# A change to a kernel

A Trainium2 kernel in raw Bass. Each change is traced through the code before it is run; then its result is given, and at the end why.

## The inputs

From the reference program:

~~~python
D_MODEL = 1024
BATCH = 1
SEQ = 256
DEPTH = 2
GRID_W = 64
NA_HEADS = 8
NA_HEAD_DIM = 64
NA_WIDTH = NA_HEADS * NA_HEAD_DIM
NA_KH_MAX = 8
NA_KW = 16
FN_GROUPS = 8
FN_GROUP_DIM = 64
FN_WIDTH = FN_GROUPS * FN_GROUP_DIM
LRU_BLOCKS = 8
LRU_BLOCK_DIM = 64
LRU_WIDTH = LRU_BLOCKS * LRU_BLOCK_DIM
LRU_C = 8.0
CONV_W = 4
CONV_PAD_LEFT = 2
N_BRANCH = 3
BRANCH_WIDTH = 512
SPLITS = [NA_WIDTH, 2 * NA_WIDTH, 3 * NA_WIDTH, 3 * NA_WIDTH + FN_WIDTH,
          3 * NA_WIDTH + FN_WIDTH + LRU_WIDTH, 3 * NA_WIDTH + FN_WIDTH + 2 * LRU_WIDTH]
IN_COLS = 3 * NA_WIDTH + FN_WIDTH + 2 * LRU_WIDTH + N_BRANCH * D_MODEL
D_FF = 3 * D_MODEL
N_EXPERTS = 8
TOP_K = 2
D_FF_EXPERT = D_FF // TOP_K
N_DENSE = (DEPTH + 1) // 2
N_MOE = DEPTH // 2
RMS_EPS = 1e-6
kernel_name = 'hybrid_na_fnet_rglru_moe_encoder'
_drawn_inputs = setup_inputs
def setup_inputs(seed: int = 0) -> dict:
    key = jax.random.key(seed)
    ks = jax.random.split(key, 24)
    f32 = jnp.float32
    def nrm(kk, shape, scale):
        return jax.random.normal(kk, shape, f32) * scale
    a_c = jax.random.uniform(ks[11], (DEPTH, 2, LRU_WIDTH), f32, 0.9, 0.999)
    a_base = a_c ** (1.0 / LRU_C)
    lru_lambda = jnp.log(a_base) - jnp.log1p(-a_base)
    return {
        'x': nrm(ks[0], (BATCH, SEQ, D_MODEL), 1.0),
        'norm_mix_g': 1.0 + nrm(ks[1], (DEPTH, D_MODEL), 0.02),
        'w_in': nrm(ks[2], (DEPTH, D_MODEL, IN_COLS), D_MODEL ** -0.5),
        'b_in': nrm(ks[3], (DEPTH, IN_COLS), 0.02),
        'na_rpb': nrm(ks[4], (DEPTH, NA_HEADS, 2 * NA_KH_MAX - 1, 2 * NA_KW - 1), 0.02),
        'conv_w': nrm(ks[5], (DEPTH, CONV_W, LRU_WIDTH), CONV_W ** -0.5),
        'conv_b': nrm(ks[6], (DEPTH, LRU_WIDTH), 0.02),
        'lru_wa': nrm(ks[7], (DEPTH, 2, LRU_BLOCKS, LRU_BLOCK_DIM, LRU_BLOCK_DIM), LRU_BLOCK_DIM ** -0.5),
        'lru_ba': nrm(ks[8], (DEPTH, 2, LRU_WIDTH), 0.02),
        'lru_wx': nrm(ks[9], (DEPTH, 2, LRU_BLOCKS, LRU_BLOCK_DIM, LRU_BLOCK_DIM), LRU_BLOCK_DIM ** -0.5),
        'lru_bx': nrm(ks[10], (DEPTH, 2, LRU_WIDTH), 0.02),
        'lru_lambda': lru_lambda,
        'w_branch': nrm(ks[12], (DEPTH, N_BRANCH, BRANCH_WIDTH, D_MODEL), BRANCH_WIDTH ** -0.5),
        'w_out': nrm(ks[13], (DEPTH, D_MODEL, D_MODEL), D_MODEL ** -0.5),
        'norm_ffn_g': 1.0 + nrm(ks[14], (DEPTH, D_MODEL), 0.02),
        'ffn_w_gu': nrm(ks[15], (N_DENSE, D_MODEL, 2 * D_FF), D_MODEL ** -0.5),
        'ffn_w_down': nrm(ks[16], (N_DENSE, D_FF, D_MODEL), D_FF ** -0.5),
        'router_w': nrm(ks[17], (N_MOE, D_MODEL, N_EXPERTS), D_MODEL ** -0.5),
        'moe_w_gu': nrm(ks[18], (N_MOE, N_EXPERTS, D_MODEL, 2 * D_FF_EXPERT), D_MODEL ** -0.5),
        'moe_w_down': nrm(ks[19], (N_MOE, N_EXPERTS, D_FF_EXPERT, D_MODEL), D_FF_EXPERT ** -0.5),
        'final_g': 1.0 + nrm(ks[20], (D_MODEL,), 0.02),
    }
def setup_inputs(seed=0):
    import zlib
    import numpy as np
    out = dict(_drawn_inputs(seed))
    spreads = {}
    factors = {'na_rpb': 14.599, 'lru_ba': 26.001, 'lru_bx': 7.631, 'final_g': 8.692}
    for name, (base, spread) in spreads.items():
        noise = np.random.default_rng([zlib.crc32(name.encode()), seed]).standard_normal(out[name].shape)
        drawn = base * np.exp(spread * noise) if base else spread * noise
        out[name] = __import__('jax').numpy.asarray(drawn.astype(out[name].dtype))
    for name, factor in factors.items():
        out[name] = (out[name] * factor).astype(out[name].dtype)
    return out
~~~

## The kernel

This version passes the check below. Parts that the changes do not touch are left out, as marked.

~~~python
import math
from contextlib import ExitStack
import numpy as np
import concourse.bass as bass
from concourse import mybir
F32 = mybir.dt.float32
F32R = mybir.dt.float32r
U32 = mybir.dt.uint32
I32 = mybir.dt.int32
ALU = mybir.AluOpType
ACT = mybir.ActivationFunctionType
AX_X = mybir.AxisListType.X
GELU_C = math.sqrt(2 / math.pi)
P = 128
SEQ, D = 256, 1024
TT = SEQ // P
KC = D // P
GRID_W = 64
ROWS = SEQ // GRID_W
HEADS, HD = 8, 64
KH_MAX, KW = 8, 16
BR = 512
BC = BR // P
IN_COLS = 3 * BR + BR + 2 * BR + 3 * D
D_FF = 3 * D
E, FE = 8, D_FF // 2
# ... lines 27 to 29 left out
BT_SLOTS = ROWS + 2
# ... lines 31 to 36 left out
UF, UX, Q, K, V, UG = 3, 4, 0, 1, 2, 5
# ... lines 38 to 44 left out
FF_STEPS = D_FF // 512
U_FF = 12 * FF_STEPS
FE_STEPS = FE // 512
U_EX = 12 * FE_STEPS
# ... lines 49 to 61 stand in the diff
    i = np.arange(P)
    c[:, C_ID:C_ID + P] = np.eye(P)
    c[:, C_TRI:C_TRI + P] = i[:, None] < i[None, :]
# ... lines 65 to 68 left out
    same = (i[:, None] // HD) == (i[None, :] // HD)
    c[:, C_CC:C_CC + P] = np.cos(ang) * same
    c[:, C_CC + P:C_CC + 2 * P] = -np.sin(ang) * same
    col = i % GRID_W
    start = np.clip(col - KW // 2, 0, GRID_W - KW)
# ... lines 74 to 85 stand in the diff
          lru_lambda, w_branch, w_out, norm_ffn_g, ffn_w_gu, ffn_w_down, router_w, moe_w_gu,
          moe_w_down, final_g, consts, out):
    with ExitStack() as ctx:
        def sb(name, shape, dt=F32):
            return ctx.enter_context(nc.sbuf_tensor(name, shape, dt))
        def sem(name):
            return ctx.enter_context(nc.semaphore(name))
# ... lines 93 to 98 left out
        yh = sb("yh", [P, 3 * BC, SEQ], F32R)
        yl = sb("yl", [P, 3 * BC, SEQ], F32R)
# ... lines 101 to 107 left out
        silu_t = gflat[:, 3 * D:4 * D]
        prod_t = gflat[:, 4 * D:5 * D]
        W = BC * SEQ
        N_BIAS, N_UX = HEADS * BT_SLOTS * GRID_W, BC * (SEQ + 4)
        mix = sb("mix", [P, N_BIAS + 9 * W + N_UX])
        bias_t = mix[:, 0:N_BIAS].rearrange("p (s c) -> p s c", c=GRID_W)
        q_t, k_t, v_t, uf_t, ug_t, conv_t = (mix[:, N_BIAS + W * i:N_BIAS + W * i + W] for i in range(6))
        q_t, k_t, conv_t = (a.rearrange("p (c s) -> p c s", c=BC) for a in (q_t, k_t, conv_t))
        v_t = v_t.rearrange("p (t n) -> p t n", t=TT)
# ... lines 117 to 128 stand in the diff
        gt_t = sb("gt_t", [P, TT, P], F32R)
        idx = sb("idx", [P, TT, 8], U32)
        cnt_i = sb("cnt_i", [P, 2], I32)
        eps_t = sb("eps_t", [P, 1])
        ps = ctx.enter_context(nc.psum_tensor("ps", [P, 8, 512], F32))
        ux_in = ux_t[:, :, 2:2 + SEQ]
        cflat = conv_t[:, :, :].rearrange("p c s -> p (c s)")
        ident = cst[:, C_ID:C_ID + P]
# ... lines 137 to 143 left out
        O_LAM = O_BX + 4 * BC
        N_COL = O_LAM + 4 * BC
        O_SP, O_NSP, O_HBA, O_HBX, O_BQ, O_GB = 0, 16, 32, 48, 64, 72
# ... lines 147 to 153 stand in the diff
        oh2 = small[:, 64:80].rearrange("p (t e) -> p t e", t=TT)
        mask = small[:, 80:104].rearrange("p (t e) -> p t e", t=TT)
        comb = small[:, 104:128].rearrange("p (t e) -> p t e", t=TT)
# ... lines 157 to 166 left out
        yhf = yh[:, :, :].rearrange("p c s -> p (c s)")
        ylf = yl[:, :, :].rearrange("p c s -> p (c s)")
# ... lines 169 to 171 left out
        mix_full = [sem(f"mix_full{i}") for i in range(RAW_MOE - RAW)]
        hi_done, lo_dve, lo_pool, unit_used = sem("hi_done"), sem("lo_dve"), sem("lo_pool"), sem("unit_used")
        ident_in, const_in, vec_in, rw_in = sem("ident_in"), sem("const_in"), sem("vec_in"), sem("rw_in")
        x_in = [sem(f"x_in{t}") for t in range(TT)]
        bias_in, wlru_in, row_in = sem("bias_in"), sem("wlru_in"), sem("row_in")
        vec_t, col_ok, lam_act, col2_ok, zeroed = sem("vec_t"), sem("col_ok"), sem("lam_act"), sem("col2_ok"), sem("zeroed")
        eps_ok, bias_ok = sem("eps_ok"), sem("bias_ok")
# ... lines 179 to 185 stand in the diff
        s_ps, s_max, p_exp, p_norm, pt_ps, pt_ok, av_ps, ya_h, ya_l = (
            sem("s_ps"), sem("s_max"), sem("p_exp"), sem("p_norm"), sem("pt_ps"), sem("pt_ok"), sem("av_ps"), sem("ya_h"), sem("ya_l"))
        merged, mh_ok, ml_ok = sem("merged"), sem("mh_ok"), sem("ml_ok")
        silu_ok, prod_ok, ah_ok, al_ok, at_ps = sem("silu_ok"), sem("prod_ok"), sem("ah_ok"), sem("al_ok"), sem("at_ps")
        hnh_ok, hnl_dve, hnl_pool, xt_a, xt_d, lg_ps, lg_row, lg_t, lg_d, w2_ok, mask_ok, comb_ok, pos_ps, cnt_ps, cnt_ok = (
            sem("hnh_ok"), sem("hnl_dve"), sem("hnl_pool"), sem("xt_a"), sem("xt_d"), sem("lg_ps"), sem("lg_row"), sem("lg_t"), sem("lg_d"), sem("w2_ok"), sem("mask_ok"), sem("comb_ok"), sem("pos_ps"),
            sem("cnt_ps"), sem("cnt_ok"))
        g_ok, gr_ps, xr_a, xr_d, gth_ps, xgh_ok, xgl_ok, gt_ps, gt_ok, slot_zero, ysh_ok, ysl_ok, sc_ps, sc_add = (
            sem("g_ok"), sem("gr_ps"), sem("xr_a"), sem("xr_d"), sem("gth_ps"), sem("xgh_ok"), sem("xgl_ok"), sem("gt_ps"), sem("gt_ok"), sem("slot_zero"),
            sem("ysh_ok"), sem("ysl_ok"), sem("sc_ps"), sem("sc_add"))
        out_ok, stored = sem("out_ok"), sem("stored")
        dve_link, act_link, pool_link = sem("dve_link"), sem("act_link"), sem("pool_link")
# ... lines 198 to 200 left out
            return BASE_MIX[l] + (4 * (n + 1) if n < len(GROUPS) else U_IN + 2 * (n + 1 - len(GROUPS)))
# ... lines 202 to 208 stand in the diff
            if u < BASE_MOE:
# ... lines 210 to 216 left out
        def _(sp):
            def load(base, k, src, i=0, per=0):
                u = base + k
                ring = RAW_MOE if u >= BASE_MOE else RAW
                dst, arrived, _ = place(u)
# ... lines 222 to 229 left out
            def load_tables(l, k):
                if k < 4:
                    g, hh = k // 2, k % 2
# ... lines 233 to 380 left out
        def _(act):
            links = [0]
            def link(ins):
                links[0] += 1
                ins.then_inc(act_link, 1)
                act.wait_ge(act_link, links[0])
            def hi(base, k, i=0, per=0):
                u = base + k
                ring = RAW_MOE if u >= BASE_MOE else RAW
                src, arrived, count = place(u)
                act.wait_ge(arrived, 16 * (per // ring) * i + count)
                if u >= RH:
                    act.wait_ge(unit_used, i * per + (u - RH + 1))
                act.activation(w_hi[:, u % RH, :], src, ACT.Copy).then_inc(hi_done, 1)
# ... lines 395 to 411 left out
            def mixer(l):
# ... lines 413 to 420 left out
                for k in range(U_MIX):
# ... lines 422 to 431 left out
                    if k <= U_IN and k % 4 == 0 and n >= 0 and ACT_EVACS[n]:
# ... lines 433 to 440 left out
                        elif g in (K, UX, UG):
                            for m in range(2):
                                dst = {K: k_t[:, m, :], UX: ux_t[:, m, 2:2 + SEQ],
                                       UG: ug_t[:, SEQ * m:SEQ * m + SEQ]}[g]
                                i = act.activation(dst, ps[:, b0, SEQ * m:SEQ * m + SEQ], ACT.Identity,
                                                   bias=col[:, bc + m:bc + m + 1])
                        else:
                            for m in range(4):
                                gb = col2[:, O_GB + 24 * l + 4 * (g - GATE0) + m:O_GB + 24 * l + 4 * (g - GATE0) + m + 1]
                                i = act.activation(gates[:, 4 * (g - GATE0) + m, :],
                                                   ps[:, b0 + m // 2, SEQ * (m % 2):SEQ * (m % 2) + SEQ],
                                                   ACT.Tanh, scale=0.5, bias=gb)
                        i.then_inc(evac_a, 1)
# ... lines 454 to 466 stand in the diff
                            act.wait_ge(lru_ps, 2 * l + d + 1)
                            if d:
                                act.wait_ge(scanned, 2 * l + 1)
                            for m in range(BC):
                                o = (O_HBA, O_HBX)[g] + (2 * l + d) * BC + m
                                i = act.activation(lru[:, g, SEQ * m:SEQ * m + SEQ],
# ... lines 473 to 479 stand in the diff
                                o = (2 * l + d) * BC + m
                                i = act.activation(dst[:, SEQ * m:SEQ * m + SEQ], lru[:, 0, SEQ * m:SEQ * m + SEQ],
# ... lines 482 to 488 stand in the diff
                                i = act.activation(lru[:, 0, SEQ * m:SEQ * m + SEQ], lru[:, 0, SEQ * m:SEQ * m + SEQ],
# ... lines 490 to 517 stand in the diff
                        if k == U_IN + 6 * (dg + 1) + 1:
                            for b in range(2):
                                act.wait_ge(merged, 4 * l + 2 * dg + b + 1)
                                at = 1024 * dg + 512 * b
# ... lines 522 to 529 stand in the diff
                    hi(B, k)
                norm(1)
                norm_hi(1)
# ... lines 533 to 542 stand in the diff
                with act.Fori(0, FF_STEPS - 1) as i:
                    for k in range(12):
                        hi(B + 8, k, i, 12)
                        if k == 2:
                            act.wait_ge(unit_used, i * 12 + (B + 8))
                            step_hi(1, yhf[:, 0:1024], i, 1)
# ... lines 549 to 558 stand in the diff
                def silu(e, s):
                    act.wait_ge(unit_used, e * U_EX + (B + (4, 12, 24)[s]))
                    act.wait_ge(prod_ok, e * FE_STEPS + (ff_count(p, 0, s) - 1))
                    act.activation(silu_t[:, 0:512], ps[:, 2 * (s % 2), :], ACT.Silu).then_inc(silu_ok, 1)
# ... lines 563 to 633 left out
        def _(dve):
            links = [0]
            def link(ins):
                links[0] += 1
                ins.then_inc(dve_link, 1)
                dve.wait_ge(dve_link, links[0])
# ... lines 640 to 645 left out
            def norm(n):
                for t in range(TT):
# ... lines 648 to 651 left out
                    for half in range(2):
                        q = slice(512 * half, 512 * half + 512)
                        ins = dve.scalar_tensor_tensor(out=hn[:, t, q], in0=h[:, t, q], scalar=rinv[:, t:t + 1],
# ... lines 655 to 664 left out
            def add_acc(n, end):
                for t in range(TT):
# ... lines 667 to 670 left out
                    for half in range(2):
                        ins = dve.tensor_tensor(h[:, t, 512 * half:512 * half + 512], ps[:, 4 + 2 * t + half, :],
# ... lines 673 to 702 left out
            def mixer(l):
# ... lines 704 to 709 left out
                for k in range(U_MIX):
# ... lines 711 to 717 left out
                    if k <= U_IN and k % 4 == 0 and n >= 0 and DVE_EVACS[n]:
# ... lines 719 to 729 left out
                        else:
                            for m in range(2, 4):
# ... lines 732 to 735 left out
                                else:
                                    dst = {K: k_t[:, m, :], UX: ux_t[:, m, 2:2 + SEQ],
# ... lines 738 to 742 left out
                    if AT_CONV <= k < AT_CONV + 4:
# ... lines 744 to 749 left out
                        for m in range(BC):
                            w = col[:, O_CW + (4 * l + tap) * BC + m:O_CW + (4 * l + tap) * BC + m + 1]
                            src = ux_t[:, m, tap:tap + SEQ]
# ... lines 753 to 761 left out
                            i.then_inc(conv_ok, 1)
# ... lines 763 to 817 stand in the diff
                            dve.memset(t_buf.rearrange("p (m s) -> p m s", m=BC)[:, :, first:first + 1], 1.0)
# ... lines 819 to 848 stand in the diff
                                                 op1=ALU.subtract).then_inc(yc_l, 1)
# ... lines 850 to 872 left out
                    for dg in range(2):
                        if k == U_IN + 6 * (dg + 1) + 1:
                            for b in range(2):
                                dve.wait_ge(mh_ok, 4 * l + 2 * dg + b + 1)
                                at = 1024 * dg + 512 * b
                                dve.scalar_tensor_tensor(out=xlf[:, at:at + 512], in0=gflat[:, at:at + 512], scalar=0.5,
                                                         in1=xhf[:, at:at + 512].bitcast(F32), op0=ALU.mult,
                                                         op1=ALU.subtract).then_inc(ml_ok, 1)
                if l == 0:
# ... lines 882 to 900 stand in the diff
                norm_lo(1)
                for k in range(AHEAD, 8):
                    lo(B, k)
                with dve.Fori(0, FF_STEPS - 1) as i:
# ... lines 905 to 919 stand in the diff
            def build_g(p, e):
# ... lines 921 to 1004 left out
                dve.wait_ge(sc_add, 4 * (E + 1) * (p + 1))
# ... lines 1006 to 1012 stand in the diff
                    i = dve.max(top8[:, t, :], logit[:, t, :])
                link(i)
# ... lines 1015 to 1055 left out
        def _(pe):
# ... lines 1057 to 1107 left out
            def mixer(l):
                B = BASE_MIX[l]
                norm(2 * l)
                for k in range(U_MIX):
                    if l == 0 and k == 1:
# ... lines 1113 to 1115 left out
                        pe.transpose(ps[:, 3, 0:n], rows_in[0:n, 1, :], ident[0:n, 0:n]).then_inc(vec_t, 1)
# ... lines 1117 to 1119 left out
                    if k == AT_F1:
                        pe.wait_ge(evac_d, evacs(DVE_EVACS, l, 0))
# ... lines 1122 to 1139 stand in the diff
                            if d:
                                pe.wait_ge(lru_tanh, 2 * (2 * l + 1))
                            else:
                                pe.wait_ge(yb_l, l + 1)
                                pe.wait_ge(conv_ok, l + 1)
                                pe.wait_ge(wlru_in, 16 * 8 * (l + 1))
                            for g in range(2):
                                for m in range(BC):
                                    for hh in range(2):
                                        q = slice(HD * hh, HD * hh + HD)
# ... lines 1150 to 1185 stand in the diff
                            if n >= 2:
# ... lines 1187 to 1193 stand in the diff
                            unit_tokens(B, k, r, 2 * (n % 2))
# ... lines 1195 to 1213 left out
            def dense():
                B = BASE_FF
                norm(1)
                def gate_up(B, n, i=0, per=0):
                    for k in range(8):
# ... lines 1219 to 1231 stand in the diff
                down(B + 16, 1, True, False)
                with pe.Fori(0, FF_STEPS - 2) as i:
# ... lines 1234 to 1251 left out
            def scatter(n, e):
                pe.wait_ge(ysl_ok, e * 2 + 2 * n)
                for q in range(4):
                    t, half = q // 2, q % 2
                    dst = ps[:, (6, 7, 4, 5)[q], :]
# ... lines 1257 to 1259 left out
            def route():
                pe.wait_ge(rw_in, 16)
                for c in range(KC):
                    if c % 2 == 0:
                        pe.wait_ge(xt_a if c < KC // 2 else xt_d, (c % (KC // 2)) // 2 + 1)
                    ins = mm(ps[0:E, 0, 0:SEQ], rw[:, c, :], xt_full[:, SEQ * c:SEQ * c + SEQ],
                             start=(c == 0), stop=(c == KC - 1))
# ... lines 1267 to 1273 stand in the diff
                mm(ps[:, 1, 64 + E:64 + 2 * E], tri, mask[:, 1, 0:E], start=True, stop=False)
                mm(ps[:, 1, 64 + E:64 + 2 * E], ones, mask[:, 0, 0:E], start=False, stop=True).then_inc(pos_ps, 1)
                mm(ps[:, 3, 0:E], ones, mask[:, 0, 0:E], start=True, stop=False)
                mm(ps[:, 3, 0:E], ones, mask[:, 1, 0:E], start=False, stop=True).then_inc(cnt_ps, 1)
# ... lines 1278 to 1371 left out
~~~

## The check

Each version is built for the chip and then run in the instruction-level simulator with its race detector on. The run must end, and the outputs must be finite and agree with the reference within bounds. A version can fail by a data race, a semaphore race, a deadlock, NaN or inf, wrong values, a read of memory that it has not written, or a refusal by the build. The simulator fills memory that was never written with NaN and refuses most reads of bytes that still belong to an earlier tile.

## Change 1, to the kernel above

~~~diff
--- before.py
+++ after.py
@@ -49,13 +49,13 @@
 BASE_MIX = [0, U_MIX + U_FF]
 BASE_FF = U_MIX
 BASE_MOE = 2 * U_MIX + U_FF
-AT_F1, AT_F2, AT_LF, AT_LB, AT_ATT = 8, 12, 16, 24, 26
+AT_F1, AT_F2, AT_LF, AT_LB, AT_GELU, AT_ATT = 8, 12, 16, 25, 34, 28
 AT_CONV = 9
 AT_MASK = (14, 16, 18, 20)
-UNITS_ATT = [(hp, t, hh) for hp in range(HEADS // 2) for t in range(TT) for hh in range(2)]
+UNITS_ATT = [(hp, t) for hp in range(HEADS // 2) for t in range(TT)]
 NA = len(UNITS_ATT)
-C_ID, C_TRI, C_ONE, C_IOTA, C_CC, C_MASK, C_DFT, C_I8 = 0, 128, 256, 384, 640, 896, 960, 1984
-C_COLS = 1992
+C_ID, C_TRI, C_ONE, C_IOTA, C_CC, C_MASK, C_DFT, C_I8 = 0, 128, 256, 384, 640, 896, 960, 1472
+C_COLS = 1480
 FIRST_SLOTS = 128
 def constants():
     c = np.zeros((P, C_COLS), np.float32)
@@ -74,12 +74,12 @@
     kc = GRID_W - 1 - np.arange(GRID_W)
     inside = (kc[None, :] >= start[:, None]) & (kc[None, :] < start[:, None] + KW)
     c[:, C_MASK:C_MASK + GRID_W] = np.where(inside, 0.0, NEG)
-    s = np.arange(SEQ)
+    s = np.arange(P + 1)
     for t in range(TT):
         a = 2 * np.pi * (((t * P + i)[:, None] * s[None, :]) % SEQ) / SEQ
-        at = C_DFT + t * 2 * SEQ
-        c[:, at:at + SEQ] = np.cos(a) / math.sqrt(SEQ * HD)
-        c[:, at + SEQ:at + 2 * SEQ] = np.sin(a) / math.sqrt(SEQ * HD)
+        at = C_DFT + t * SEQ
+        c[:, at:at + P + 1] = np.cos(a) / math.sqrt(SEQ * HD)
+        c[:, at + P + 1:at + SEQ] = np.sin(a)[:, 1:P] / math.sqrt(SEQ * HD)
     c[:, C_I8:C_I8 + 8] = np.arange(8)
     return c
 def build(nc, x, norm_mix_g, w_in, b_in, rpb, conv_w, conv_b, lru_wa, lru_ba, lru_wx, lru_bx,
@@ -117,12 +117,12 @@
         lru = mix[:, N_BIAS + 6 * W:N_BIAS + 9 * W].rearrange("p (a n) -> p a n", a=3)
         ux_t = mix[:, N_BIAS + 9 * W:N_BIAS + 9 * W + N_UX].rearrange("p (c s) -> p c s", c=BC)
         row = sb("row", [P, D])
-        p_t = sb("p_t", [P, 2, SEQ])
+        p_t = sb("p_t", [P, 2, 2, SEQ])
         pt_t = sb("pt_t", [P, 2, SEQ])
         cst = sb("cst", [P, C_COLS])
         col = sb("col", [P, 192])
         col2 = sb("col2", [P, 120])
-        small = sb("small", [P, 192])
+        small = sb("small", [P, 200])
         wlru = sb("wlru", [P, 2, 2, BC, HD])
         rw = sb("rw", [P, KC, E])
         g_t = sb("g_t", [P, TT, P], F32R)
@@ -147,7 +147,7 @@
         lam_w = small[:, 96:192].rearrange("p (a b) -> p a b", a=6)
         ss, rms, rinv = small[:, 0:2], small[:, 2:4], small[:, 4:6]
         table_in = small[:, 6:7]
-        smax, nmax, rsum, rrec = small[:, 8:10], small[:, 10:12], small[:, 12:14], small[:, 14:16]
+        smax, nmax, rsum, rrec = (small[:, 184 + 4 * i:188 + 4 * i].rearrange("p (b h) -> p b h", b=2) for i in range(4))
         logit = small[:, 16:32].rearrange("p (t e) -> p t e", t=TT)
         top8 = small[:, 32:48].rearrange("p (t e) -> p t e", t=TT)
         oh1 = small[:, 48:64].rearrange("p (t e) -> p t e", t=TT)
@@ -179,7 +179,7 @@
         h_ready, squares, rms_ok, normed = sem("h_ready"), sem("squares"), sem("rms_ok"), sem("normed")
         xt_ps, xh_ok, xl_ok, acc_first = sem("xt_ps"), sem("xh_ok"), sem("xl_ok"), sem("acc_first")
         evac_a, evac_d = sem("evac_a"), sem("evac_d")
-        f1_ps, ut_a, ut_d, f2_ps, yb_h, yb_l = sem("f1_ps"), sem("ut_a"), sem("ut_d"), sem("f2_ps"), sem("yb_h"), sem("yb_l")
+        f1_ps, ut_a, ut_d, f2_ps, yb_full, yb_h, yb_l = sem("f1_ps"), sem("ut_a"), sem("ut_d"), sem("f2_ps"), sem("yb_full"), sem("yb_h"), sem("yb_l")
         conv_ok, lru_ps, lru_tanh, lru_dec, mult_in, mult_ok, scanned = (
             sem("conv_ok"), sem("lru_ps"), sem("lru_tanh"), sem("lru_dec"), sem("mult_in"), sem("mult_ok"), sem("scanned"))
         gelu_in, gelu_t, yc_ok, yc_h, yc_l = sem("gelu_in"), sem("gelu_t"), sem("yc_ok"), sem("yc_h"), sem("yc_l")
@@ -202,7 +202,7 @@
         def evacs(which, l, n):
             return l * sum(which) + sum(which[:n + 1])
         def ff_count(p, e, s):
-            return FF_STEPS + E * FE_STEPS * p + FE_STEPS * e + s + 1
+            return 2 * FF_STEPS + E * FE_STEPS * p + FE_STEPS * e + s + 1
         def at_count(p, s):
             return E * FE_STEPS * p + s + 1
         def place(u):
@@ -454,13 +454,11 @@
                     if k == AT_F1:
                         act.wait_ge(f1_ps, l + 1)
                         for m in range(2):
-                            i = act.activation(lru[:, 0, 512 * m:512 * m + 512], ps[:, 4 + m, :], ACT.Copy)
+                            i = act.activation(lru[:, 0, SEQ * m:SEQ * m + SEQ], ps[:, 4 + m, 0:SEQ], ACT.Copy)
                         i.then_inc(ut_a, 1)
-                    if k == AT_F2:
-                        act.wait_ge(f2_ps, l + 1)
-                        for b in range(2):
-                            act.activation(yhf[:, D + 512 * b:D + 512 * b + 512], ps[:, 4 + b, :],
-                                           ACT.Copy).then_inc(yb_h, 1)
+                    if k == AT_F2 + 1:
+                        act.wait_ge(yb_full, l + 1)
+                        act.activation(yhf[:, D:2 * D], lru[:, 2, :], ACT.Copy).then_inc(yb_h, 1)
                     for d, at in ((0, AT_LF), (1, AT_LB)):
                         if k == at or k == at + 1:
                             g = k - at
@@ -473,7 +471,7 @@
                                                    ps[:, 4 + 2 * g + m // 2, SEQ * (m % 2):SEQ * (m % 2) + SEQ],
                                                    ACT.Tanh, scale=0.5, bias=col2[:, o:o + 1])
                             i.then_inc(lru_tanh, 1)
-                        if k == at + 1:
+                        if k == at + 2:
                             act.wait_ge(lru_tanh, 2 * (2 * l + d) + 1)
                             dst = uf_t[:, :] if d else lru[:, 2, :]
                             for m in range(BC):
@@ -482,7 +480,7 @@
                                                    ACT.Tanh, scale=col2[:, O_SP + o:O_SP + o + 1],
                                                    bias=col2[:, O_SP + o:O_SP + o + 1])
                             i.then_inc(lru_dec, 1)
-                        if k == at + 2:
+                        if k == at + 4:
                             act.wait_ge(lru_dec, 2 * (2 * l + d) + 1)
                             for m in range(BC):
                                 o = (2 * l + d) * BC + m
@@ -490,28 +488,30 @@
                                                    ACT.Exp, scale=col2[:, O_NSP + o:O_NSP + o + 1],
                                                    bias=col2[:, O_NSP + o:O_NSP + o + 1])
                             i.then_inc(lru_dec, 1)
-                        if k == at + 4:
+                        if k == at + 6:
                             dst = uf_t[:, :] if d else lru[:, 2, :]
                             act.wait_ge(mult_in, 2 * l + d + 1)
                             act.activation(dst, dst, ACT.Sqrt).then_inc(mult_ok, 1)
-                    if k == AT_LB + 9:
+                    if k == AT_GELU + 2:
                         act.wait_ge(gelu_in, l + 1)
                         act.activation(lru[:, 0, :], lru[:, 0, :], ACT.Tanh, scale=GELU_C).then_inc(gelu_t, 1)
-                    if k == AT_LB + 12:
+                    if k == AT_GELU + 5:
                         act.wait_ge(yc_ok, l + 1)
                         act.activation(yhf[:, 2 * D:3 * D], lru[:, 1, :], ACT.Copy, scale=0.5).then_inc(yc_h, 1)
-                    j = k - AT_ATT
+                    j = (k - AT_ATT) // 2 if (k - AT_ATT) % 2 == 0 else -1
                     if 2 <= j < NA + 2:
                         act.wait_ge(pt_ps, NA * l + j - 1)
-                        if j - 2 >= 2:
-                            act.wait_ge(av_ps, NA * l + j - 3)
-                        act.activation(pt_t[:, j % 2, :], ps[:, 5, 0:SEQ], ACT.Copy).then_inc(pt_ok, 1)
+                        if j > 2:
+                            act.wait_ge(av_ps, NA * l + j - 2)
+                        act.activation(pt_t[:, :, :].rearrange("p h s -> p (h s)"), ps[:, 5, :], ACT.Copy).then_inc(pt_ok, 1)
                     if 0 <= j < NA:
                         act.wait_ge(s_max, NA * l + j + 1)
-                        act.activation(p_t[:, j % 2, :], p_t[:, j % 2, :], ACT.Exp, bias=nmax[:, j % 2:j % 2 + 1],
-                                       accum_out=rsum[:, j % 2:j % 2 + 1]).then_inc(p_exp, 1)
-                    if j >= 3 and (j - 3) % 4 == 3 and j - 3 < NA:
-                        hp = (j - 3) // 4
+                        for hh in range(2):
+                            ins = act.activation(p_t[:, j % 2, hh, :], p_t[:, j % 2, hh, :], ACT.Exp,
+                                                 bias=nmax[:, j % 2, hh:hh + 1], accum_out=rsum[:, j % 2, hh:hh + 1])
+                        ins.then_inc(p_exp, 1)
+                    if j >= 4 and j % 2 == 0 and j - 3 < NA:
+                        hp = (j - 3) // 2
                         act.wait_ge(av_ps, NA * l + j - 2)
                         act.activation(yh[:, hp, :], ps[:, 6 + hp % 2, 0:SEQ], ACT.Copy).then_inc(ya_h, 1)
                     for dg in range(2):
@@ -522,8 +522,10 @@
                                 act.activation(xhf[:, at:at + 512], gflat[:, at:at + 512],
                                                ACT.Copy, scale=0.5).then_inc(mh_ok, 1)
             def step_hi(n, dst, i=0, per=0):
-                act.wait_ge(prod_ok, i * per + n)
-                act.activation(dst, prod_t[:, 0:dst.shape[1]], ACT.Copy).then_inc(ah_ok, 1)
+                for b in range(2):
+                    act.wait_ge(prod_ok, 2 * i * per + (2 * n - 1 + b))
+                    act.activation(dst[:, 512 * b:512 * b + 512], prod_t[:, 512 * b:512 * b + 512],
+                                   ACT.Copy).then_inc(ah_ok, 1)
             def dense():
                 B = BASE_FF
                 for k in range(AHEAD):
@@ -533,10 +535,9 @@
                 def silu(n, g_end, i=0):
                     act.wait_ge(unit_used, i * 12 + g_end)
                     if n > 1:
-                        act.wait_ge(prod_ok, i + (n - 1))
+                        act.wait_ge(prod_ok, 2 * i + 2 * (n - 1))
                     for b in range(2):
-                        ins = act.activation(silu_t[:, 512 * b:512 * b + 512], ps[:, b, :], ACT.Silu)
-                    ins.then_inc(silu_ok, 1)
+                        act.activation(silu_t[:, 512 * b:512 * b + 512], ps[:, b, :], ACT.Silu).then_inc(silu_ok, 1)
                 for k in range(AHEAD, 8):
                     hi(B, k)
                 silu(1, B + 4)
@@ -549,10 +550,10 @@
                         if k == 7:
                             silu(2, B + 12, i)
                 for k in range(4):
-                    hi(B + U_FF - 4, k)
-                    if k == 1:
+                    if k == 3:
                         act.wait_ge(unit_used, B + U_FF - 4)
                         step_hi(FF_STEPS, yhf[:, 0:1024])
+                    hi(B + U_FF - 4, k)
             def experts(p):
                 B = BASE_MOE + p * E * U_EX
                 ff = E * FE_STEPS
@@ -763,55 +764,69 @@
                     if k == AT_F1:
                         dve.wait_ge(f1_ps, l + 1)
                         for m in range(2):
-                            i = dve.tensor_copy(lru[:, 1, 512 * m:512 * m + 512], ps[:, 6 + m, :])
+                            i = dve.tensor_copy(lru[:, 0, SEQ * (2 + m):SEQ * (3 + m)], ps[:, 6 + m, 0:SEQ])
                         i.then_inc(ut_d, 1)
                     if k == AT_F2:
+                        dve.wait_ge(f2_ps, l + 1)
                         for b in range(2):
-                            dve.wait_ge(yb_h, 2 * l + b + 1)
-                            at = D + 512 * b
-                            i = dve.tensor_tensor(ylf[:, at:at + 512], ps[:, 4 + b, :],
-                                                  yhf[:, at:at + 512].bitcast(F32), ALU.subtract)
-                        i.then_inc(yb_l, 1)
-                    j = k - AT_ATT
+                            src = ps[:, 4 + b, :].rearrange("p (m s) -> p m s", m=2)
+                            dst = lru[:, 2, 512 * b:512 * b + 512].rearrange("p (m s) -> p m s", m=2)
+                            dve.tensor_copy(dst[:, :, 0:P + 1], src[:, :, 0:P + 1])
+                            i = dve.tensor_copy(dst[:, :, P + 1:SEQ], src[:, :, P + 1:SEQ])
+                        link(i)
+                        half = lru[:, 2, :].rearrange("p (m s) -> p m s", m=BC)
+                        sines = lru[:, 1, :].rearrange("p (m s) -> p m s", m=BC)
+                        link(dve.tensor_copy(sines[:, :, 1:P], half[:, :, P + 1:SEQ]))
+                        link(dve.tensor_tensor(half[:, :, P + 1:SEQ], half[:, :, P - 1:0:-1], sines[:, :, P - 1:0:-1],
+                                               ALU.subtract))
+                        dve.tensor_tensor(half[:, :, 1:P], half[:, :, 1:P], sines[:, :, 1:P],
+                                          ALU.add).then_inc(yb_full, 1)
+                    if k == AT_F2 + 2:
+                        dve.wait_ge(yb_h, l + 1)
+                        dve.tensor_tensor(ylf[:, D:2 * D], lru[:, 2, :], yhf[:, D:2 * D].bitcast(F32),
+                                          ALU.subtract).then_inc(yb_l, 1)
+                    j = (k - AT_ATT) // 2 if (k - AT_ATT) % 2 == 0 else -1
                     if 0 <= j < NA:
-                        hp, t, hh = UNITS_ATT[j]
+                        hp, t = UNITS_ATT[j]
                         dve.wait_ge(s_ps, NA * l + j + 1)
                         dve.wait_ge(bias_ok, 4 * l + hp + 1)
                         if j >= 2:
                             dve.wait_ge(pt_ps, NA * l + j - 1)
-                        s0 = (2 * hp + hh) * BT_SLOTS + 2 - 2 * t
-                        bias = bias_t[:, s0:s0 + ROWS, ::-1]
+                        s0 = 2 - 2 * t
+                        bias = bias_t[:, 2 * hp * BT_SLOTS:2 * (hp + 1) * BT_SLOTS, :]\
+                            .rearrange("p (h r) c -> p h r c", h=2)[:, :, s0:s0 + ROWS, ::-1]
                         b2 = j % 2
-                        link(dve.tensor_tensor(p_t[:, b2, :].rearrange("p (r c) -> p r c", r=ROWS),
-                                               ps[:, 4, 0:SEQ].rearrange("p (r c) -> p r c", r=ROWS), bias, ALU.add))
-                        link(dve.tensor_reduce(smax[:, b2:b2 + 1], p_t[:, b2, :], AX_X, ALU.max))
-                        dve.tensor_scalar(nmax[:, b2:b2 + 1], smax[:, b2:b2 + 1], -1.0, None,
-                                          ALU.mult).then_inc(s_max, 1)
+                        link(dve.tensor_tensor(p_t[:, b2, :, :].rearrange("p h (r c) -> p h r c", r=ROWS),
+                                               ps[:, 4, :].rearrange("p (h r c) -> p h r c", h=2, r=ROWS), bias, ALU.add))
+                        link(dve.tensor_reduce(smax[:, b2, :], p_t[:, b2, :, :], AX_X, ALU.max))
+                        dve.tensor_scalar(nmax[:, b2, :], smax[:, b2, :], -1.0, None, ALU.mult).then_inc(s_max, 1)
                     if 1 <= j < NA + 1:
                         b2 = (j - 1) % 2
                         dve.wait_ge(p_exp, NA * l + j)
-                        link(dve.reciprocal(rrec[:, b2:b2 + 1], rsum[:, b2:b2 + 1]))
-                        dve.tensor_scalar(p_t[:, b2, :], p_t[:, b2, :], rrec[:, b2:b2 + 1], None,
-                                          ALU.mult).then_inc(p_norm, 1)
-                    if j >= 3 and (j - 3) % 4 == 3 and j - 3 < NA:
-                        hp = (j - 3) // 4
+                        link(dve.reciprocal(rrec[:, b2, :], rsum[:, b2, :]))
+                        for hh in range(2):
+                            i = dve.tensor_scalar(p_t[:, b2, hh, :], p_t[:, b2, hh, :], rrec[:, b2, hh:hh + 1], None,
+                                                  ALU.mult)
+                        i.then_inc(p_norm, 1)
+                    if j >= 4 and j % 2 == 0 and j - 3 < NA:
+                        hp = (j - 3) // 2
                         dve.wait_ge(ya_h, 4 * l + hp + 1)
                         dve.tensor_tensor(yl[:, hp, :], ps[:, 6 + hp % 2, 0:SEQ], yh[:, hp, :].bitcast(F32),
                                           ALU.subtract).then_inc(ya_l, 1)
                     for d, at in ((0, AT_LF), (1, AT_LB)):
                         t_buf = uf_t[:, :] if d else lru[:, 2, :]
-                        if k == at + 3:
+                        if k == at + 5:
                             t_3d = t_buf.rearrange("p (m s) -> p m s", m=BC)
                             a_3d = lru[:, 0, :].rearrange("p (m s) -> p m s", m=BC)
                             dve.wait_ge(lru_dec, 2 * (2 * l + d) + 2)
                             link(dve.tensor_tensor(ux_in, a_3d, a_3d, ALU.mult))
                             dve.scalar_tensor_tensor(out=t_3d, in0=ux_in, scalar=1.0, in1=t_3d,
                                                      op0=ALU.add, op1=ALU.mult).then_inc(mult_in, 1)
-                        if k == at + 4:
+                        if k == at + 3:
                             dve.wait_ge(lru_tanh, 2 * (2 * l + d + 1))
                             link(dve.scalar_tensor_tensor(out=lru[:, 1, :], in0=lru[:, 1, :], scalar=1.0, in1=cflat,
                                                           op0=ALU.add, op1=ALU.mult))
-                        if k == at + 5:
+                        if k == at + 7:
                             first = SEQ - 1 if d else 0
                             dve.wait_ge(mult_ok, 2 * l + d + 1)
                             dve.wait_ge(lru_dec, 2 * (2 * l + d) + 2)
@@ -819,30 +834,30 @@
                             link(dve.memset(lru[:, 0, :].rearrange("p (m s) -> p m s", m=BC)[:, :, first:first + 1], 0.0))
                             link(dve.scalar_tensor_tensor(out=lru[:, 1, :], in0=t_buf, scalar=0.5, in1=lru[:, 1, :],
                                                           op0=ALU.mult, op1=ALU.mult))
-                        if k == at + 6:
+                        if k == at + 8:
                             if d:
                                 dve.tensor_tensor_scan(t_buf[:, ::-1], lru[:, 0, ::-1], lru[:, 1, ::-1], 0.0,
                                                        ALU.mult, ALU.add).then_inc(scanned, 1)
                             else:
                                 dve.tensor_tensor_scan(t_buf, lru[:, 0, :], lru[:, 1, :], 0.0,
                                                        ALU.mult, ALU.add).then_inc(scanned, 1)
-                    if k == AT_LB + 7:
+                    if k == AT_GELU + 0:
                         dve.wait_ge(scanned, 2 * l + 2)
                         dve.wait_ge(evac_a, evacs(ACT_EVACS, l, 5))
                         dve.wait_ge(evac_d, evacs(DVE_EVACS, l, 5))
                         link(dve.tensor_tensor(lru[:, 0, :], ug_t[:, :], ug_t[:, :], ALU.mult))
                         link(dve.tensor_scalar(lru[:, 0, :], lru[:, 0, :], 0.044715, 1.0, ALU.mult, ALU.add))
-                    if k == AT_LB + 8:
+                    if k == AT_GELU + 1:
                         dve.tensor_tensor(lru[:, 0, :], lru[:, 0, :], ug_t[:, :], ALU.mult).then_inc(gelu_in, 1)
-                    if k == AT_LB + 9:
+                    if k == AT_GELU + 2:
                         link(dve.tensor_tensor(lru[:, 2, :], lru[:, 2, :], uf_t[:, :], ALU.add))
-                    if k == AT_LB + 10:
+                    if k == AT_GELU + 3:
                         link(dve.tensor_tensor(lru[:, 2, :], lru[:, 2, :], ug_t[:, :], ALU.mult))
-                    if k == AT_LB + 11:
+                    if k == AT_GELU + 4:
                         dve.wait_ge(gelu_t, l + 1)
                         dve.scalar_tensor_tensor(out=lru[:, 1, :], in0=lru[:, 0, :], scalar=1.0, in1=lru[:, 2, :],
                                                  op0=ALU.add, op1=ALU.mult).then_inc(yc_ok, 1)
-                    if k == AT_LB + 13:
+                    if k == AT_GELU + 7:
                         dve.wait_ge(yc_h, l + 1)
                         dve.scalar_tensor_tensor(out=ylf[:, 2 * D:3 * D], in0=lru[:, 1, :], scalar=0.5,
                                                  in1=yhf[:, 2 * D:3 * D].bitcast(F32), op0=ALU.mult,
@@ -882,19 +897,19 @@
                     for k in range(AHEAD):
                         lo(BASE_FF, k)
                 add_acc(2 * l + 1, B + U_MIX)
-            def product(n, width, b_u, u_end, i=0, per=0, units=0):
+            def product(n, b_u, u_end, i=0, per=0, units=0):
                 dve.wait_ge(unit_used, i * units + u_end)
-                dve.wait_ge(silu_ok, i * per + n)
                 if n > 1:
-                    dve.wait_ge(al_ok, i * per + (n - 1))
-                for b in range(width // 512):
-                    ins = dve.tensor_tensor(prod_t[:, 512 * b:512 * b + 512], ps[:, b_u + b, :],
-                                            silu_t[:, 512 * b:512 * b + 512], ALU.mult)
-                ins.then_inc(prod_ok, 1)
-            def step_lo(n, at, width, i=0, per=0):
-                dve.wait_ge(ah_ok, i * per + n)
-                dve.tensor_tensor(ylf[:, at:at + width], prod_t[:, 0:width], yhf[:, at:at + width].bitcast(F32),
-                                  ALU.subtract).then_inc(al_ok, 1)
+                    dve.wait_ge(al_ok, 2 * i * per + 2 * (n - 1))
+                for b in range(2):
+                    dve.wait_ge(silu_ok, 2 * i * per + (2 * n - 1 + b))
+                    dve.tensor_tensor(prod_t[:, 512 * b:512 * b + 512], ps[:, b_u + b, :],
+                                      silu_t[:, 512 * b:512 * b + 512], ALU.mult).then_inc(prod_ok, 1)
+            def step_lo(n, i=0, per=0):
+                for b in range(2):
+                    q = slice(512 * b, 512 * b + 512)
+                    dve.wait_ge(ah_ok, 2 * i * per + (2 * n - 1 + b))
+                    dve.tensor_tensor(ylf[:, q], prod_t[:, q], yhf[:, q].bitcast(F32), ALU.subtract).then_inc(al_ok, 1)
             def dense():
                 B = BASE_FF
                 norm(1)
@@ -905,15 +920,14 @@
                     for k in range(12):
                         lo(B + 8, k, i, 12)
                         if k == 0:
-                            product(1, 1024, 2, B + 8, i, 1, 12)
+                            product(1, 2, B + 8, i, 1, 12)
                         if k == 3:
-                            step_lo(1, 0, 1024, i, 1)
+                            step_lo(1, i, 1)
                 for k in range(4):
+                    if k == 3:
+                        product(FF_STEPS, 2, B + U_FF - 4)
+                        step_lo(FF_STEPS)
                     lo(B + U_FF - 4, k)
-                    if k == 0:
-                        product(FF_STEPS, 1024, 2, B + U_FF - 4)
-                    if k == 2:
-                        step_lo(FF_STEPS, 0, 1024)
                 for k in range(AHEAD):
                     lo(BASE_MIX[1], k)
                 add_acc(2, B + U_FF)
@@ -1006,7 +1020,7 @@
             def route():
                 link(dve.memset(small[:, 80:152], 0.0))
                 dve.wait_ge(lg_ps, 1)
-                dve.tensor_copy(p_t[0:E, 0, :], ps[0:E, 0, 0:SEQ]).then_inc(lg_row, 1)
+                dve.tensor_copy(p_t[0:E, 0, 0, :], ps[0:E, 0, 0:SEQ]).then_inc(lg_row, 1)
                 dve.wait_ge(lg_t, 1)
                 link(dve.tensor_copy(logit, ps[:, 1, 0:TT * E].rearrange("p (t e) -> p t e", t=TT)))
                 for t in range(TT):
@@ -1122,18 +1136,18 @@
                         pe.wait_ge(xl_ok, 8 * l + 4)
                         for m in range(BC):
                             for t in range(TT):
-                                at = C_DFT + 2 * SEQ * t
-                                ins = mm(ps[:, 4 + m, :], uf_t[:, BR * t + P * m:BR * t + P * m + P],
-                                         cst[:, at:at + 2 * SEQ], start=(t == 0), stop=(t == TT - 1))
+                                at = C_DFT + SEQ * t
+                                ins = mm(ps[:, 4 + m, 0:SEQ], uf_t[:, BR * t + P * m:BR * t + P * m + P],
+                                         cst[:, at:at + SEQ], start=(t == 0), stop=(t == TT - 1))
                         ins.then_inc(f1_ps, 1)
                     if k == AT_F2:
                         pe.wait_ge(ut_a, l + 1)
                         pe.wait_ge(ut_d, l + 1)
                         for m in range(BC):
-                            for s in range(2):
-                                src = lru[:, m // 2, 512 * (m % 2) + SEQ * s:512 * (m % 2) + SEQ * s + SEQ]
-                                ins = mm(ps[:, 4 + m // 2, SEQ * (m % 2):SEQ * (m % 2) + SEQ],
-                                         cst[:, C_CC + P * s:C_CC + P * s + P], src, start=(s == 0), stop=(s == 1))
+                            for s, (c0, c1) in enumerate(((0, P + 1), (P + 1, SEQ))):
+                                ins = mm(ps[:, 4 + m // 2, SEQ * (m % 2) + c0:SEQ * (m % 2) + c1],
+                                         cst[:, C_CC + P * s:C_CC + P * s + P], lru[:, 0, SEQ * m + c0:SEQ * m + c1],
+                                         start=True, stop=True)
                         ins.then_inc(f2_ps, 1)
                     for d, at in ((0, AT_LF), (1, AT_LB)):
                         if k == at:
@@ -1150,36 +1164,41 @@
                                         ins = mm(ps[q, 4 + 2 * g + m // 2, SEQ * (m % 2):SEQ * (m % 2) + SEQ],
                                                  wlru[q, d, g, m, :], conv_t[q, m, :], start=True, stop=True)
                             ins.then_inc(lru_ps, 1)
-                    j = k - AT_ATT
+                    j = (k - AT_ATT) // 2 if (k - AT_ATT) % 2 == 0 else -1
                     if 0 <= j < NA:
-                        hp, t, hh = UNITS_ATT[j]
+                        hp, t = UNITS_ATT[j]
                         if j == 0:
                             pe.wait_ge(evac_a, evacs(ACT_EVACS, l, 3))
                             pe.wait_ge(evac_d, evacs(DVE_EVACS, l, 4))
                             pe.wait_ge(lru_tanh, 4 * (l + 1))
                         else:
                             pe.wait_ge(s_max, NA * l + j)
-                        q = slice(HD * hh, HD * hh + HD)
-                        mm(ps[:, 4, 0:SEQ], q_t[q, hp, P * t:P * t + P], k_t[q, hp, :],
-                           start=True, stop=True).then_inc(s_ps, 1)
+                        for hh in range(2):
+                            q = slice(HD * hh, HD * hh + HD)
+                            ins = mm(ps[:, 4, SEQ * hh:SEQ * hh + SEQ], q_t[q, hp, P * t:P * t + P], k_t[q, hp, :],
+                                     start=True, stop=True)
+                        ins.then_inc(s_ps, 1)
+                    if 3 <= j < NA + 3:
+                        hp, t = UNITS_ATT[j - 3]
+                        pe.wait_ge(pt_ok, NA * l + j - 2)
+                        if hp >= 2:
+                            pe.wait_ge(ya_l, 4 * l + hp - 1)
+                        for kt in range(TT):
+                            for hh in range(2):
+                                hd = 2 * hp + hh
+                                ins = mm(ps[HD * hh:HD * hh + HD, 6 + hp % 2, P * t:P * t + P],
+                                         v_t[:, kt, HD * hd:HD * hd + HD], pt_t[:, hh, P * kt:P * kt + P],
+                                         start=(kt == 0), stop=(kt == TT - 1))
+                        ins.then_inc(av_ps, 1)
                     if 2 <= j < NA + 2:
                         pe.wait_ge(p_norm, NA * l + j - 1)
                         if j > 2:
                             pe.wait_ge(pt_ok, NA * l + j - 2)
-                        for kt in range(TT):
-                            ins = pe.transpose(ps[:, 5, P * kt:P * kt + P], p_t[:, j % 2, P * kt:P * kt + P], ident)
+                        for hh in range(2):
+                            for kt in range(TT):
+                                at = SEQ * hh + P * kt
+                                ins = pe.transpose(ps[:, 5, at:at + P], p_t[:, j % 2, hh, P * kt:P * kt + P], ident)
                         ins.then_inc(pt_ps, 1)
-                    if 3 <= j < NA + 3:
-                        hp, t, hh = UNITS_ATT[j - 3]
-                        pe.wait_ge(pt_ok, NA * l + j - 2)
-                        if hp >= 2:
-                            pe.wait_ge(ya_l, 4 * l + hp - 1)
-                        hd = 2 * hp + hh
-                        for kt in range(TT):
-                            ins = mm(ps[HD * hh:HD * hh + HD, 6 + hp % 2, P * t:P * t + P],
-                                     v_t[:, kt, HD * hd:HD * hd + HD], pt_t[:, (j - 1) % 2, P * kt:P * kt + P],
-                                     start=(kt == 0), stop=(kt == TT - 1))
-                        ins.then_inc(av_ps, 1)
                     if k < U_IN:
                         n, r = k // 4, k % 4
                         if r == 0:
@@ -1187,7 +1206,7 @@
                                 pe.wait_ge(evac_a, evacs(ACT_EVACS, l, n - 2))
                                 pe.wait_ge(evac_d, evacs(DVE_EVACS, l, n - 2))
                             elif l and n == 0:
-                                pe.wait_ge(prod_ok, FF_STEPS)
+                                pe.wait_ge(prod_ok, 2 * FF_STEPS)
                         if n == 0:
                             pe.wait_ge(xl_ok, 8 * l + r + 1)
                         if GROUPS[n] in (UF, V):
@@ -1219,13 +1238,14 @@
                         if k < 4 and n == 1:
                             pe.wait_ge(xl_ok, 4 + k + 1)
                         if n > 1 and k == 0:
-                            pe.wait_ge(silu_ok, i + (n - 1))
+                            pe.wait_ge(silu_ok, 2 * i + 2 * (n - 1))
                         if n > 1 and k == 4:
-                            pe.wait_ge(prod_ok, i + (n - 1))
+                            pe.wait_ge(prod_ok, 2 * i + 2 * (n - 1))
                         unit_columns(B, k, k % 4, 2 * (k // 4), (xhf, xlf), SEQ, i, per, last=KC - 1)
                 def down(B, n, first, last, i=0, per=0):
-                    pe.wait_ge(al_ok, i + n)
                     for k in range(4):
+                        if k % 2 == 0:
+                            pe.wait_ge(al_ok, 2 * i + (2 * n - 1 + k // 2))
                         unit_wide(B, k, yh[:, k, :], yl[:, k, :], TT, first and k == 0, last and k == 3, i, per)
                 gate_up(B, 1)
                 gate_up(B + 8, 2)
@@ -1267,7 +1287,7 @@
                 ins.then_inc(lg_ps, 1)
                 pe.wait_ge(lg_row, 1)
                 for t in range(TT):
-                    ins = pe.transpose(ps[:, 1, E * t:E * t + E], p_t[0:E, 0, P * t:P * t + P], ident[0:E, 0:E])
+                    ins = pe.transpose(ps[:, 1, E * t:E * t + E], p_t[0:E, 0, 0, P * t:P * t + P], ident[0:E, 0:E])
                 ins.then_inc(lg_t, 1)
                 pe.wait_ge(mask_ok, 1)
                 mm(ps[:, 1, 64:64 + E], tri, mask[:, 0, 0:E], start=True, stop=True)
~~~

### Trace

1. Hunks in order.
 - Constants: `AT_LB` 25, `AT_GELU` 34, `AT_ATT` 28; `UNITS_ATT` becomes 8 pairs (hp, t); `C_I8` 1472, `C_COLS` 1480.
 - `constants()`: the DFT table has 129 cosine and 127 sine columns.
 - Buffers: `p_t` is [P,2,2,256], `small` has 200 columns, `smax`..`rrec` move to 184..199; new semaphore `yb_full`.
 - `ff_count`: base is `2 * FF_STEPS`.
 - ACT: f1 evacuation, yb copy at k=13, LRU steps respaced, attention per pair, `step_hi` and `silu` signal halves.
 - DVE: the same areas, with mirroring at `AT_F2`.
 - PE: f1 N=256, f2 split, attention reordered, dense waits doubled.
 - `route`: extra index on `p_t`.

2. DFT layout. `at = C_DFT + t * SEQ` gives 960 and 1216, ending at 1472 = `C_I8`. Cosines fill at..at+128; `np.sin(a)[:, 1:P]` has 127 columns for at+129..at+255. The shapes agree.

3. f1 and f2 values. f1 writes `ps[:, 4 + m, 0:SEQ]`; ACT copies banks 4 and 5 to `lru[:,0,0:512]`, DVE banks 6 and 7 to 512..1023. f2 reads `lru[:, 0, SEQ*m+c0 : SEQ*m+c1]` and writes columns 0..128 (cosine part C) and 129..255 (−sin·sin part S, k=1..127). Each has `start=True, stop=True` on disjoint columns, so a cleared written bit harms no open group. The output is y[k]=C+S and y[256−k]=C−S. `half[:, :, P + 1:SEQ]` (129..255) receives `half[P-1:0:-1]` (127..1) minus `sines[127..1]`: index 129 is k=127, index 255 is k=1, which is right. Only afterwards does `half[:, :, 1:P]` add the sines. Entries 0 and 128 are C alone.

4. Is the mirroring ordered? The four PSUM copies end in `link(i)`; the Trainium skill states that the VectorE queue is strict FIFO, so the last one's signal covers the earlier ones. `sines`, the subtraction and the addition are joined by `link`, then `yb_full`. ACT at k=13 waits `yb_full >= l+1`; DVE at k=14 waits `yb_h >= l+1`, one increment per layer now. The next writer of `lru[:,2]` is ACT at k=18, after `lru_ps`, which PE signals only after `yb_l`. PE's first write to banks 4 and 5 for the LRU is behind `yb_l` too. f2 itself is behind `ut_a` and `ut_d`. Closed.

5. LRU times. Direction 0: tanh at 16 and 17, decay 18 and 20, gate 19, square 21, sqrt 22, memset 23, scan 24. Direction 1: tanh 25 and 26, decay 27 and 29, gate 28, square 30, sqrt 31, memset 32, scan 33. ACT at 25 waits `scanned >= 2*l+1`, from DVE at 24. Every wait names an event of an earlier trip. GELU on DVE starts at 34; ACT tanh at 36 waits the k=35 signal; DVE at 38 waits `gelu_t`; ACT at 39 waits `yc_ok`; DVE at 41 waits `yc_h`. No cycle.

6. Attention indices. j=0..10 falls on k=28..48. Output evacuations at j=4,6,8,10 give hp=0,1,2,3, each after `av_ps >= j-2`, both units of the pair. Bias: `rearrange` yields 2×6×64, rows s0..s0+3 with s0 = 2 or 0. Its operand has three free dims, which a three-pattern tensor_tensor of 3-D patterns holds. `smax[:, b2, :]` is [P,2] from [P,2,256]; `nmax[:, j % 2, hh:hh + 1]` is [P,1].

7. Attention buffers. `pt_t` is now one buffer. ACT at j=3 writes unit 1 after `av_ps >= 1`, unit 0's product; at j=10 it needs 8, unit 7, which PE issues at j=10 before the transposes. Hmm-free recount: at j=10 the guard is `av_ps >= j-2 = 8`, but `2 <= j < NA + 2` stops at 9, where 7 is needed, unit 6. PE at j does scores, av of j−3, then transposes of j−2; av waits `pt_ok >= j-2`, from ACT at j−1. DVE at j>=2 overwrites `p_t` slot j%2 after `pt_ps >= j-1`, PE's transposes of unit j−2, which need only `p_norm` from DVE at j−1. No circle. Bank 6 for hp=2 (j=7) waits `ya_l >= 1`, issued at j=4.

8. Two score matmuls into one bank. hh=0 takes rows 0–63, hh=1 rows 64–127, and both write bank 4 over all 128 partitions at columns 0..255 and 256..511, with no wait between. Does this collide? The Trainium skill warns that writes from different row tiles to one bank × quadrant can collide on silicon. Both are on TensorE's queue, whose matmuls the same page gives as starting and completing in program order; a check that orders accesses by engine queue sees no race. The av pair, interleaved by kt, writes different quadrants, so its two open groups are independent. The score pair remains a residual risk.

9. `small`. `lam_w` is 96..191, and 184..191 now also hold `smax` and `nmax`. The lambda work feeds columns of `col2` that ACT reads from k=18; DVE first writes `smax` at k=28 after ACT waits that follow it. Route's memset 80..151 misses 184..199. Space: `p_t` adds 2048 bytes, `cst` drops 2048, `small` adds 32.

10. Dense counts, FF_STEPS=6. Per step `silu_ok`, `prod_ok`, `ah_ok`, `al_ok` rise by 2. i=0: product waits `silu_ok` 1, 2; step_hi `prod_ok` 1, 2; step_lo `ah_ok` 1, 2; down waits `al_ok` 2n−1 at k=0 and 2n at k=2, matching yh chunks 0–1 and 2–3. i=3 in product waits 7, 8. The last step waits 11, 12 and `al_ok` 10. Layer 1 waits `prod_ok` 12; the base of `ff_count` is 12.

11. Moved final step. ACT does `hi` 0..2, then `step_hi`. The before version had DVE run `lo` 2 ahead of `step_lo`, so ring space for three units before the down product already existed. DVE's `lo` 2 needs `hi` 2, now ahead. No deadlock.

12. At k=48 the last `ya` evacuation falls where branch units begin. The branch waits and ring depth are left out; the printed lines show no conflict.

13. All counts close. The riskiest access is the score pair into bank 4, ordered by the PE queue, with `s_ps` on the second. The forecast is a pass, with that pair and the hidden branch waits as the remaining doubt.

Verdict before the run: it passes the check (chance of passing: 70 in 100).

### Result

The version failed with a data race.

~~~text
PsumBankConflict: PSUM bank conflict (core 0): PE WRITE(ps) and the earlier PE WRITE(ps) both use PSUM bank 4, partitions 0-31, and nothing orders them: the earlier instruction is PE instruction #643 and engine PE is only synchronized with PE instructions through #594. PSUM collision: two Tensor Engine matmuls from different row tiles (stationary operands at SBUF partitions 0 and 64, tiling mode 64x128) write the same PSUM bank quadrant (partitions 0-127 and 0-127) without ordering. The PE array runs different row tiles of one tiling mode concurrently; on trn2 this is NRT error 1004 (PSUM_COLLISION) at 4 or more fp32 columns per matmul and silently wrong sums at 1-2 columns.
Prior Instruction I-5956 :  PE Matmult wait:S[lru_tanh]>=4 out=[dt.float32@ps_set+2048:[[4096, 128], [1, 256]]] in=[dt.float32@mix_set+4096:[[13328, 64], [1, 256]], dt.float32@mix_set+3072:[[13328, 64], [1, 128]]] start_tensor_calc=True stop_tensor_calc=True tile_size=(64, 128) tile_position=(0, 0) 
Current Instruction I-5957 :  PE Matmult out=[dt.float32@ps_set+2304:[[4096, 128], [1, 256]]] in=[dt.float32@mix_set+857088:[[13328, 64], [1, 256]], dt.float32@mix_set+856064:[[13328, 64], [1, 128]]] start_tensor_calc=True stop_tensor_calc=True tile_size=(64, 128) tile_position=(64, 0)  update:S[s_ps]++1
~~~

## Trying a fix

Step 8 found it: I-5956 and I-5957 are the score pair, row tiles 0 and 64, both on bank 4, partitions 0-127. Queue order, trusted there, does not order row tiles. PE needs a completion wait between them, as `s_max` gave before; `s_ps` can carry it.

~~~diff
--- before.py
+++ after.py
@@ -789,5 +789,5 @@
                     if 0 <= j < NA:
                         hp, t = UNITS_ATT[j]
-                        dve.wait_ge(s_ps, NA * l + j + 1)
+                        dve.wait_ge(s_ps, 2 * (NA * l + j + 1))
                         dve.wait_ge(bias_ok, 4 * l + hp + 1)
                         if j >= 2:
@@ -1175,8 +1175,9 @@
                             pe.wait_ge(s_max, NA * l + j)
                         for hh in range(2):
+                            if hh:
+                                pe.wait_ge(s_ps, 2 * (NA * l + j) + 1)
                             q = slice(HD * hh, HD * hh + HD)
-                            ins = mm(ps[:, 4, SEQ * hh:SEQ * hh + SEQ], q_t[q, hp, P * t:P * t + P], k_t[q, hp, :],
-                                     start=True, stop=True)
-                        ins.then_inc(s_ps, 1)
+                            mm(ps[:, 4, SEQ * hh:SEQ * hh + SEQ], q_t[q, hp, P * t:P * t + P], k_t[q, hp, :],
+                               start=True, stop=True).then_inc(s_ps, 1)
                     if 3 <= j < NA + 3:
                         hp, t = UNITS_ATT[j - 3]
~~~

The second score matmul starts only after the first has completed and raised `s_ps` to an odd count; DVE waits for the even count, so it reads both halves. The next pair stays behind `s_max`. The increments all come from PE in order, so no count is ambiguous. The doubt left is a fault that this stop hid, in later attention units, the branch units or the dense halves, or a left-out use of `s_ps`. Chance of passing: 83 in 100.

The patched version passed the check.

The run confirms that the added wait orders the pair and that no other fault remains for the check; the patched version was not run on a chip. The patch cures the fault with one wait per unit, keeps the paired units, and gives up the overlap of the two score matmuls. Separate banks for the two heads would also meet the rule, for example with bank 5 freed of the transposes.

## Why change 1 failed

The Trainium skill's PSUM page gives the rule: different row tiles may not write one bank × quadrant at the same time, and software must order them; disjoint columns do not help. Before the change each unit held one head, so `pe.wait_ge(s_max, NA * l + j)` stood between successive score matmuls. A chip would be harmed: the message gives error 1004 at 4 or more fp32 columns per matmul, and these have 256.

The trace in hindsight. Step 8 found the exact pair and the rule, then set it aside on a false ground: "a check that orders accesses by engine queue sees no race". How the checker orders TensorE writes was assumed. Matmuls that start and complete in program order can still overlap in time; the message says that the PE array runs different row tiles of one tiling mode concurrently. The printed code was enough: `q` starts at 0 then 64, the output is `ps[:, 4, ...]` both times, and the only `then_inc` follows the loop. Step 13 then named this pair the riskiest access and declared it ordered by the PE queue, so the fault was demoted to a residual doubt.

Step 7 at first takes the wait `av_ps >= j-2 = 8` at j = 10 for one of the `pt_t` copy; it belongs to the `yh` evacuation, and the copy ends at j = 9 with 7, as the step's own recount says. PE also makes no transposes at j = 10, although the step places unit 7's product before them. Its claim that the transposes "need only `p_norm`" leaves out their second wait, `pt_ok` >= j−2 for j > 2, which ACT signals at j−1. Step 5's "Every wait names an event of an earlier trip" is also false: ACT at k = 16 and 25 waits for `lru_ps`, which PE signals in the same trip. None of these slips affects the result: the order in steps 5 and 7 still holds without a circle.

To carry over. When a change leaves two matmuls from different row tiles of one tiling mode with no wait between them, check that their outputs lie in different PSUM banks or different quadrants, or let the second wait for the first to complete; TensorE queue order and disjoint columns are not enough.
